# A change to a kernel

A Trainium2 kernel in raw Bass. Each change is traced through the code before it is run; then its result is given, and at the end why.

## The inputs

From the reference program:

~~~python
D_MODEL = 1024
BATCH = 1
SEQ = 512
DEPTH = 1
D_CONV = D_MODEL
CONV_K = 3
HEAD_DIM = 64
N_HEADS = D_MODEL // HEAD_DIM
N_KV_HEADS = 4
GROUP = N_HEADS // N_KV_HEADS
D_ATTN = N_HEADS * HEAD_DIM
D_KV = N_KV_HEADS * HEAD_DIM
WINDOW = 128
BLOCK = 128
ROPE_THETA = 10000.0
D_FF = 2816
N_MOD = 9
EPS = 1e-6
ADA_INIT = 0.5
NEG_INF = -1e30
IN_SPLITS = [D_CONV, D_CONV, D_CONV, D_ATTN, D_KV, D_KV, D_MODEL, D_MODEL]
IN_OFFSETS = [int(o) for o in np.cumsum(IN_SPLITS)[:-1]]
D_IN = int(sum(IN_SPLITS))
MEM_LEN = 256
MIX_WIDTH = D_MODEL
HGRN_WIDTH = MIX_WIDTH // 2
MLSTM_WIDTH = MIX_WIDTH - HGRN_WIDTH
HGRN_HEADS = 4
HGRN_HEAD_DIM = HGRN_WIDTH // HGRN_HEADS
MLSTM_HEADS = 4
MLSTM_HEAD_DIM = MLSTM_WIDTH // MLSTM_HEADS
CONV_WIDTH = 5
XATTN_HEADS = 4
XATTN_HEAD_DIM = D_MODEL // XATTN_HEADS
D_FF_2 = 4 * D_MODEL
CHUNK = 64
NORM_EPS = 1e-6
MLSTM_FGATE_BIAS = 3.0
D_IN_2 = 5 * HGRN_WIDTH + 4 * MLSTM_WIDTH + 4 * MLSTM_HEADS
_drawn_inputs = setup_inputs
def setup_inputs(seed=0):
    out = dict(first_inputs(seed))
    for name, value in second_inputs(seed + 1).items():
        if name != "x":
            out[name + "_2"] = value
    return out
def setup_inputs(seed=0):
    import zlib
    import numpy as np
    out = dict(_drawn_inputs(seed))
    spreads = {}
    factors = {'g_ffn1': 5.853,
     'sinks': 8.0,
     'g_ffn2': 6.203,
     'norm_xattn_2': 8.0,
     'norm_mem_2': 7.83,
     'hgrn_norm_2': 2.776,
     'mlstm_conv_b_2': 8.0,
     'mlstm_norm_2': 3.161,
     'norm_mlp_2': 6.451}
    for name, (base, spread) in spreads.items():
        noise = np.random.default_rng([zlib.crc32(name.encode()), seed]).standard_normal(out[name].shape)
        drawn = base * np.exp(spread * noise) if base else spread * noise
        out[name] = __import__('jax').numpy.asarray(drawn.astype(out[name].dtype))
    for name, factor in factors.items():
        out[name] = (out[name] * factor).astype(out[name].dtype)
    return out
~~~

## The kernel

This version passes the check below. Parts that the changes do not touch are left out, as marked.

~~~python
from contextlib import ExitStack
import numpy as np
import concourse.bass as bass
from concourse import mybir
ALU = mybir.AluOpType
ACT = mybir.ActivationFunctionType
AX_X = mybir.AxisListType.X
F32 = mybir.dt.float32
F32R = mybir.dt.float32r
U8 = mybir.dt.uint8
P = 128
S = 512
D = 1024
DC = D // P
NB = S // P
EPS = 1e-6
N_MOD = 9
N_ADA = N_MOD * DC
FF = 2816
FF_PARTS = (8, 8, 6)
HD = 64
N_KV = 4
N_Q = 16
MEM = 256
NH2 = 4
LEVELS = 7
ITEMS = 2 * LEVELS + 4
EVENTS = 3 + 2 * (LEVELS + 1)
ML_STEPS = 7
MLP_PARTS = 4
SCORE_SCALE = HD ** -0.5
XATTN_SCALE = (D // NH2) ** -0.5
MLSTM_SCALE = P ** -0.5
V_FFN_LEN = 2 * (FF // P) + len(FF_PARTS) * DC
V_MIX = V_FFN_LEN
V_CONV = V_MIX + 12
V_CP = V_CONV + 24
V_AP = V_CP + 16
V_WO = V_AP + 16
V_FFN = (0, V_WO + DC)
V_GATE = V_FFN[1] + V_FFN_LEN
V_HG = V_GATE + 1
V_ML = V_HG + 5 * NH2
V_WO2 = V_ML + 4 * NH2
V_XK = V_WO2 + DC
V_XV = V_XK + DC
V_XQ = V_XV + DC
V_XO = V_XQ + DC
V_MLP = V_XO + DC
V_END = V_MLP + 2 * MLP_PARTS * DC
ADA_HEAD_N = 2 * DC
ADA_TAIL = 4
ADA_PART = (16, 36, 56, 72)
PART_LEN = 44
def raw_of(v):
    if v >= V_FFN_LEN:
        return v + N_ADA
    part = v // 24
    base, k, gu = ADA_HEAD_N + PART_LEN * part, v - 24 * part, 2 * FF_PARTS[part]
    return base + 2 * k if k < gu + ADA_TAIL else base + gu + ADA_TAIL + k
def raw_of_ada(a):
    if a < ADA_HEAD_N:
        return a
    part = sum(a >= start for start in ADA_PART[1:])
    return ADA_HEAD_N + PART_LEN * part + 2 * (a - ADA_PART[part]) + 1
def chunks_of(v):
    return FF_PARTS[2] if any(base + 60 <= v < base + V_FFN_LEN for base in V_FFN) else DC
J_FFN = (0, 46)
J_Y, J_O, J_M = 22, 30, 38
J_Y2, J_XO, J_MLP = 68, 76, 84
N_FFN1, N_MIX, N_FFN2, N_FINAL, N_MIX2, N_MEM, N_XATTN, N_MLP, N_OUT = range(9)
def columns(*names):
    at, where = 0, {}
    for name, n in names:
        where[name] = at
        at += n
    return where, at
VEC, N_VEC = columns(("c", DC), ("b_ada", N_ADA), ("gain", 9 * DC), ("conv_w", 3 * DC), ("b_in", 36), ("b_gate", 2),
                     ("lb", 8), ("hgrn_g", NH2), ("mconv_w", 5 * DC), ("mconv_b", DC), ("mlstm_g", NH2),
                     ("sinks", N_Q))
CON, N_CON = columns(("ident", P), ("ones", P), ("rot", P), ("tri", 2 * P), ("win", 2 * P), ("sel", 8 * P))
SUM, NEG_MAX, SINK, DEN, RDEN, ROW_MAX = range(6)
def build(nc, x_in, mem_in, vec_in, con_in, rope_in, mask_in, w8_in, w6_in, out):
    with ExitStack() as ctx:
        def sb(name, shape, dt=F32):
            return ctx.enter_context(nc.sbuf_tensor(name, shape, dt))
        def sem(name):
            return ctx.enter_context(nc.semaphore(name))
        bank = [ctx.enter_context(nc.psum_tensor(f"bank{i}", [P, S], F32)) for i in range(8)]
# ... lines 90 to 119 left out
        WORK = 16100
        work = sb("work", [P, WORK])
        at = [0]
        def place(*shape):
            n = int(np.prod(shape))
            assert at[0] + n <= WORK, (at, n)
            a = work[:, at[0]:at[0] + n]
            at[0] += n
            return a.rearrange("p (a b) -> p a b", b=shape[1]) if len(shape) == 2 else a
# ... lines 129 to 173 left out
        def vcol(name, i=0, rows=P):
            return vec[0:rows, VEC[name] + i:VEC[name] + i + 1]
        def mod(kind, c):
            return mods[:, kind * DC + c:kind * DC + c + 1]
        SH = {N_FFN1: 0, N_MIX: 3, N_FFN2: 6}
        def shift(n, c):
            return mod(SH[n], c) if n in SH else zero_col[:, 0:1]
# ... lines 181 to 185 left out
        w_hi = sem("w_hi")
        w_split = sem("w_split")
        unit_done = sem("unit_done")
        evac = [sem(f"evac{i}") for i in range(2)]
# ... lines 190 to 218 left out
        def x_ready(eng, n, c):
            if n == N_FFN1:
                return eng.wait_ge(x_landed, 16)
            if n == N_MEM:
                return eng.wait_ge(mem_landed, 16)
            if n == N_MIX2:
                return eng.wait_ge(normed_done, DC * N_FINAL + c + 1)
            v = {N_MIX: V_MIX - DC, N_FFN2: V_WO, N_FINAL: V_GATE - DC, N_XATTN: V_WO2, N_MLP: V_XO,
                 N_OUT: V_END - DC}[n] + c
            eng.wait_ge(evac[v % 2], v // 2 + 1)
        def norm_src(n, c):
            return memT[:, c, :] if n == N_MEM else xT[:, c, :]
        def width(n):
            return MEM if n == N_MEM else S
        H_AT = {N_FFN1: 0, N_MIX: 8, N_FFN2: 16, N_MIX2: 24, N_MEM: 32, N_XATTN: 40, N_MLP: 48}
        def h_out(n, c):
            return (mem_hi[:, c, :], mem_lo[:, c, :]) if n == N_MEM else (hhi[:, c, :], hlo[:, c, :])
        def pairs(t, m):
            return t.rearrange("p (j a m) -> p j a m", a=2, m=m)
        def fsrc(s, dr, k):
            if k == 0:
                return s[f"f{dr}"]
            n = S >> k
            return fprod[dr][:, S - 2 * n:S - n]
        diag = scT[:, :].rearrange("p (b c) -> p b c", c=S + P)[:, :, 0:P]
        def slot_units(i):
            return range(V_CONV + 2 * i, V_CONV + 2 * i + 2) if i < 12 else range(V_CP + 4 * (i - 12), V_CP + 4 * (i - 11))
        def s_range(dr, b):
            if dr == 0:
                return b * P, S, sum(S - i * P for i in range(b))
            return 0, (b + 1) * P, sum((i + 1) * P for i in range(b))
        def unit_groups():
            out = []
            for h in range(NH2):
                nxt = range(V_HG + 5 * (h + 1), V_HG + 5 * (h + 2)) if h + 1 < NH2 else range(V_ML, V_ML + 4)
                out.append(("hg", h, list(nxt)))
            for h in range(NH2):
                out.append(("ml", h, list(range(V_ML + 4 * (h + 1), V_ML + 4 * (h + 2))) if h + 1 < NH2 else []))
            return out
        ITEM_SLOTS = [range(0, 4), range(4, 7), range(7, 10), range(10, 14), range(14, ITEMS)]
        @block.sync
        def _(sp):
            sp.dma_start(vec[:], vec_in).then_inc(small_in, 16)
            def load(u, w, kc=DC):
                src = w8_in if kc == DC else w6_in
                sp.dma_start(raw[u % 4][:, 0:kc * P], src[w]).then_inc(landed[u % 4], 16)
            user = {raw_of(v): (w_split, v + 1) for v in range(V_END)}
            user |= {raw_of_ada(a): (ada_step, DC * (a + 1)) for a in range(N_ADA)}
            def load_at(u, w, kc=DC):
                if u >= 4:
                    sp.wait_ge(*user[u - 4])
                load(u, w, kc)
            for u in range(4):
                load_at(u, u)
            with sp.Fori(1, ADA_HEAD_N // 4) as i:
                for k in range(4):
                    sp.wait_ge(ada_step, DC * (k - 3) + 4 * DC * i)
                    load(k, 4 * i + k)
            for part, kc in enumerate(FF_PARTS):
                v0, a0 = 24 * part, ADA_PART[part]
                u0 = raw_of(v0)
                for u in range(u0, u0 + 8):
                    load_at(u, u)
                with sp.Fori(1, kc // 2) as i:
                    for k in range(4):
                        sp.wait_ge(w_split, v0 + k - 1 + 4 * i)
                        load(u0 + 2 * k, u0 + 2 * k + 8 * i)
                        sp.wait_ge(ada_step, DC * (a0 + k - 1) + 4 * DC * i)
                        load(u0 + 2 * k + 1, u0 + 2 * k + 1 + 8 * i)
                for c in range(DC):
                    u = raw_of(v0 + 2 * kc + c)
                    load_at(u, u if kc == DC else c, kc)
                    if c < ADA_TAIL:
                        load_at(u + 1, u + 1 if kc == DC else u0 + 4 * kc + c)
            def run(v0, v1, w0, kc=DC):
                for k in range(4):
                    load_at(raw_of(v0 + k), w0 + k, kc)
                if v1 - v0 >= 8:
                    with sp.Fori(1, (v1 - v0) // 4) as i:
                        for k in range(4):
                            sp.wait_ge(w_split, v0 + k - 3 + 4 * i)
                            load(raw_of(v0 + k), w0 + k + 4 * i, kc)
                for k in range((v1 - v0) // 4 * 4, v1 - v0):
                    load_at(raw_of(v0 + k), w0 + k, kc)
            down2 = V_FFN[1] + 60
            row0 = raw_of(V_MIX) - DC
            run(V_MIX, down2, row0)
            run(down2, V_GATE, DC, FF_PARTS[2])
            run(V_GATE, V_END, row0 + down2 - V_MIX)
            sp.wait_ge(stored, 16 * DC)
        @block.gpsimd
        def _(pool):
            pool.dma_start(xT[:], x_in).then_inc(x_landed, 16)
            pool.dma_start(con[:], con_in).then_inc(con_landed, 16)
            pool.dma_start(rope, rope_in).then_inc(rope_in_s, 16)
            pool.dma_start(mask_f32, mask_in).then_inc(mask_landed, 16)
            for n in range(9):
                w = width(n)
                if n == N_MEM:
                    pool.wait_ge(op_ready, J_Y2 + DC)
                    pool.dma_start(memT, mem_in).then_inc(mem_landed, 16)
                for c in range(1, DC - 1):
                    pool.wait_ge(sq_done, DC * n + c + 1)
                    if c > 1:
                        pool.wait_ge(sq_added, (DC - 2) * n + c - 1)
                    nc.gpsimd.tensor_tensor(square_sum[:, 0:w], square_sum[:, 0:w], square[c % 2][:, 0:w],
                                            ALU.add).then_inc(sq_added, 1)
        @block.scalar
        def _(act):
            nxt = [0]
            def split(v, dv=0, u=None, du=0):
                kc = chunks_of(v)
                u = raw_of(v) if u is None else u
                act.wait_ge(landed[u % 4], 16 * (u // 4 + 1) + 16 * du)
                if v >= 2 or not isinstance(dv, int):
                    act.wait_ge(unit_done, v - 1 + 4 * dv)
                nc.scalar.activation(whi[v % 2][:, 0:kc * P], raw[u % 4][:, 0:kc * P], ACT.Copy).then_inc(w_hi, 1)
            def split_next(v):
                if nxt[0] <= v + 1 < V_END:
                    split(v + 1)
                    nxt[0] = v + 2
            def norm_square(n, c):
                w = width(n)
                x_ready(act, n, c)
                if c == 0 and n > 0:
                    act.wait_ge(sum_done, n)
                if c > 2:
                    act.wait_ge(sq_added, (DC - 2) * n + c - 2)
                dst = square_sum if c == 0 else square[c % 2]
                nc.scalar.activation(dst[:, 0:w], norm_src(n, c), ACT.Square).then_inc(sq_done, 1)
            def norm_stats(n, start=0):
                w = width(n)
                for c in range(start, DC):
                    norm_square(n, c)
                act.wait_ge(sum_done, n + 1)
                if n > 0:
                    act.wait_ge(normed_done, DC * n)
                nc.scalar.activation(rstd[:, 0:w], bank[4][:, 0:w], ACT.Ln, bias=eps_col[:, 0:1],
                                     scale=1.0 / D).then_inc(rstd_ln, 1)
                act.wait_ge(rstd_ln, n + 1)
                nc.scalar.activation(rstd[:, 0:w], rstd[:, 0:w], ACT.Exp, scale=-0.5).then_inc(rstd_done, 1)
            def norm_hi(n, free=None):
                w = width(n)
                for c in range(DC):
                    act.wait_ge(normed_done, DC * n + c + 1)
                    if free is not None and c == 0:
                        act.wait_ge(unit_done, free)
                    nc.scalar.activation(h_out(n, c)[0], normed[c % 2][:, 0:w], ACT.Identity,
                                         bias=shift(n, c)).then_inc(h_hi, 1)
            def operand_hi(j, c):
                nc.scalar.activation(ghi[:, c, :], opnd[j % 2][:], ACT.Copy).then_inc(op_hi, 1)
            def evacuate(v, out_ap, func, bias=None, scale=1.0, n=S):
                b = bank[v % 2][:, 0:n]
                if bias is None:
                    nc.scalar.activation(out_ap, b, func, scale=scale).then_inc(evac[v % 2], 1)
                else:
                    nc.scalar.activation(out_ap, b, func, bias=bias, scale=scale).then_inc(evac[v % 2], 1)
            def swiglu(f):
                base, j0 = V_FFN[f], J_FFN[f]
                for part, kc in enumerate(FF_PARTS):
                    v0, j1 = base + 24 * part, j0 + 8 * part
                    def body(i, last):
                        ru = 2 if f == 0 else 1
                        for k in range(2):
# ... lines 383 to 386 left out
                            if k == 0:
                                split(v + 2, i, raw_of(v + 2), ru * i)
                            elif not last:
                                split(v0, i + 1, raw_of(v0), ru * (i + 1))
                            else:
                                split(v + 2 + 4 * i)
                            act.wait_ge(evac[1], (v + 1) // 2 + 1 + 2 * i)
                            if isinstance(i, int):
                                g = slice(2 * i + k, 2 * i + k + 1)
                            else:
# ... lines 397 to 403 left out
                    for c in range(DC):
                        split(v0 + 2 * kc + c + 1)
                        if part == 2 and c > 0:
                            norm_square((N_MIX, N_FINAL)[f], c - 1)
                nxt[0] = base + V_FFN_LEN + 1
            act.wait_ge(small_in, 16)
            nc.scalar.activation(cact[:], vec[:, VEC["c"]:VEC["c"] + DC], ACT.Silu).then_inc(cact_ready, 1)
# ... lines 411 to 431 left out
            def step_exp(i, S_, n_keys_lo, sink):
                act.wait_ge(neg_max, i + 1)
                for hh in range(4):
                    ins = nc.scalar.activation(S_[i % 2][:, hh, n_keys_lo:], S_[i % 2][:, hh, n_keys_lo:], ACT.Exp,
                                               bias=stat[:, i % 2, NEG_MAX, hh:hh + 1],
                                               accum_out=stat[:, i % 2, SUM, hh:hh + 1])
                if sink:
                    act.wait_ge(sink_sum, i + 1)
                    ins = nc.scalar.activation(stat[:, i % 2, SINK, :], stat[:, i % 2, SINK, :], ACT.Exp)
                ins.then_inc(exp_done, 1)
            def step_turned(i, dst, kbs):
                act.wait_ge(turned, i + 1)
                if i > 0:
                    act.wait_ge(pv_done, i)
                for kb in kbs:
                    ins = nc.scalar.activation(dst[:, kb, :], bank[4 + kb][:], ACT.Copy)
                ins.then_inc(turned_out, 1)
            def kbs_of(i):
                return range(0 if i % 4 else 1, 2)
            def conv_unit(v):
                c, k = divmod(v - V_CONV, 3)
                split_next(v)
                if k == 0:
# ... lines 455 to 457 left out
                    elif c >= 2:
                        vp = V_CONV + 3 * (c - 2) + 1
                        act.wait_ge(evac[vp % 2], vp // 2 + 1)
                    evacuate(v, gate_in[c % 2][:], ACT.Copy)
# ... lines 462 to 464 left out
            def gate_unit(v, base):
                c, k = divmod(v - base, 2)
                split_next(v)
                if k == 0:
                    act.wait_ge(unit_done, v + 1)
                    if v >= V_CP + 4:
                        act.wait_ge(evac[(v - 3) % 2], (v - 3) // 2 + 1)
                    else:
                        vp = V_CONV + 3 * (6 + c) + 1
                        act.wait_ge(evac[vp % 2], vp // 2 + 1)
                    evacuate(v, gate_in[c % 2][:], ACT.Sigmoid)
# ... lines 476 to 505 left out
            norm_hi(N_MIX2)
            split_next(V_GATE)
            def b_in(i):
                return vcol("b_in", i)
            act.wait_ge(unit_done, V_GATE + 1)
            nc.scalar.activation(row["ig"][0:8, :], bank[V_GATE % 2][0:8, :], ACT.Identity,
                                 bias=vcol("b_gate", 0, 8)).then_inc(evac[V_GATE % 2], 1)
            nc.scalar.activation(row["z"][0:8, :], bank[2][0:8, :], ACT.Identity,
                                 bias=vcol("b_gate", 1, 8)).then_inc(gate_chain, 1)
# ... lines 515 to 559 left out
            def head_square(src):
                nc.scalar.activation(square[0][:], src, ACT.Square).then_inc(hsq_done, 1)
            def head_rstd(h):
                act.wait_ge(hsum_done, h + 1)
                nc.scalar.activation(rstd[:], bank[4][:], ACT.Ln, bias=eps_col[:, 0:1], scale=1.0 / P).then_inc(hln_done, 1)
                act.wait_ge(hln_done, h + 1)
                nc.scalar.activation(rstd[:], rstd[:], ACT.Exp, scale=-0.5).then_inc(hrs_done, 1)
            def head_hi(h):
                act.wait_ge(op_src, h + 1)
                nc.scalar.activation(ghi[:, h, :], opnd[h % 2][:], ACT.Copy).then_inc(op_hi, 1)
# ... lines 570 to 617 left out
            for c in range(DC):
                split_next(V_WO2 + c)
            norm_stats(N_MEM)
            norm_hi(N_MEM, V_WO2)
            for c in range(DC):
                v = V_XK + c
# ... lines 624 to 626 left out
            for c in range(DC):
                v = V_XV + c
                split_next(v)
                act.wait_ge(unit_done, v + 1)
# ... lines 631 to 633 left out
            norm_stats(N_XATTN)
            norm_hi(N_XATTN, V_XQ)
            for c in range(DC + 4):
                v = V_XQ + c
                if c < DC:
                    split_next(v)
# ... lines 640 to 655 left out
            def mlp(i, last):
                for c in range(DC):
                    v = V_MLP + c
                    split(v + 1, 4 * i, raw_of(v + 1), 4 * i)
                    act.wait_ge(unit_done, v + 1 + 16 * i)
                    nc.scalar.activation(gate_in[c % 2][:], bank[v % 2][:], ACT.Relu).then_inc(evac[v % 2], 1)
                    act.wait_ge(op_src, 8 + c + 1 + DC * i)
                    nc.scalar.activation(ghi[:, c, :], opnd[c % 2][:], ACT.Copy).then_inc(op_hi, 1)
                for c in range(DC):
                    v = V_MLP + DC + c
                    if c < DC - 1 or not last:
                        split(v + 1, 4 * i, raw_of(v + 1), 4 * i)
                    if last and c > 0:
                        norm_square(N_OUT, c - 1)
# ... lines 670 to 677 left out
        def _(dve):
            nxt = [0]
            def split(v, dv=0):
                kc = chunks_of(v)
                u = raw_of(v)
                dve.wait_ge(w_hi, v + 1 + 4 * dv)
                nc.vector.tensor_tensor(wlo[v % 2][:, 0:kc * P], raw[u % 4][:, 0:kc * P],
                                        whi[v % 2][:, 0:kc * P].bitcast(F32), ALU.subtract).then_inc(w_split, 1)
            def split_next(v):
                if nxt[0] <= v + 1 < V_END:
                    split(v + 1)
                    nxt[0] = v + 2
            def stt(out_ap, in0, scalar, in1, op0, op1):
                return nc.vector.scalar_tensor_tensor(out=out_ap, in0=in0, scalar=scalar, in1=in1, op0=op0, op1=op1)
            def norm(n):
                w = width(n)
                dve.wait_ge(rstd_done, n + 1)
                def rest(c):
                    dve.wait_ge(h_hi, H_AT[n] + c + 1)
                    hi, lo = h_out(n, c)
                    stt(lo, normed[c % 2][:, 0:w], shift(n, c), hi.bitcast(F32), ALU.add,
                        ALU.subtract).then_inc(h_ready, 1)
                for c in range(DC):
                    if n in H_AT:
                        if c >= 2:
                            rest(c - 2)
                        if H_AT[n] + c >= 2:
                            dve.wait_ge(h_ready, H_AT[n] + max(c - 1, 0))
                        dst = normed[c % 2][:, 0:w]
                    else:
                        dst = xT[:, c, :]
                    stt(dst, norm_src(n, c), gscale[:, n * DC + c:n * DC + c + 1], rstd[:, 0:w], ALU.mult,
                        ALU.mult).then_inc(normed_done, 1)
                if n in H_AT:
                    rest(DC - 2)
                    rest(DC - 1)
            def operand_lo(j, c, src=None, bufs=None):
                hi, lo = bufs or (ghi, glo)
                dve.wait_ge(op_hi, j + 1)
                nc.vector.tensor_tensor(lo[:, c, :], opnd[j % 2][:] if src is None else src,
                                        hi[:, c, :].bitcast(F32), ALU.subtract).then_inc(op_ready, 1)
            def residual(v, c, scale=None, dv=0):
                dve.wait_ge(unit_done, v + 1 + 4 * dv)
                if scale is None:
                    ins = nc.vector.tensor_tensor(xT[:, c, :], bank[v % 2][:], xT[:, c, :], ALU.add)
                else:
                    ins = stt(xT[:, c, :], bank[v % 2][:], scale, xT[:, c, :], ALU.mult, ALU.add)
                ins.then_inc(evac[v % 2], 1)
            def ada(a, da=0):
                u, acc = raw_of_ada(a), ada_acc[a % 4]
                straight = isinstance(da, int)
                dve.wait_ge(landed[u % 4], 16 * (u // 4 + 1) + (4 if a < ADA_HEAD_N else 8) * da)
                if a >= 4 or not straight:
                    dve.wait_ge(ada_done, a - 3 + da)
                for c in range(DC):
# ... lines 733 to 739 left out
            def take_mods(a0, a1, upto=None):
                dve.wait_ge(ada_done, upto or a1)
                nc.vector.tensor_tensor(mods[:, a0:a1], bank[7][:, a0:a1], vec[:, VEC["b_ada"] + a0:VEC["b_ada"] + a1],
                                        ALU.add).then_inc(mods_done, 1)
            def swiglu(f):
                base, j0 = V_FFN[f], J_FFN[f]
                for part, kc in enumerate(FF_PARTS):
                    v0, j1 = base + 24 * part, j0 + 8 * part
                    def body(i, last):
                        for k in range(2):
# ... lines 750 to 753 left out
                            if k == 0:
                                split(v + 2, i)
                            elif not last:
                                split(v0, i + 1)
                            else:
# ... lines 759 to 762 left out
                            dve.wait_ge(unit_done, v + 2 + 4 * i)
                            if j >= 2 or not isinstance(i, int) or i > 0:
                                dve.wait_ge(op_ready, j - 1 + 2 * i)
                            nc.vector.tensor_tensor(opnd[k][:], bank[1][:], gate_in[k][:], ALU.mult).then_inc(evac[1], 1)
                            dve.wait_ge(op_hi, j + 1 + 2 * i)
                            if isinstance(i, int):
                                g = slice(2 * i + k, 2 * i + k + 1)
                            else:
# ... lines 771 to 789 left out
                    if f == 0:
                        take_mods(max(3 * DC, ADA_PART[part]), ADA_PART[part + 1])
                nxt[0] = base + V_FFN_LEN + 1
            for t, val in ((zero_col, 0.0), (eps_col, EPS)):
                nc.vector.memset(t[:], val)
# ... lines 795 to 899 left out
            def take_output(i):
                g, n = divmod(i, 4)
                half = (g % 2) * HD
                dve.wait_ge(pv_done, i + 1)
                nc.vector.tensor_copy(qT[half:half + HD, 4 * (g // 2):4 * (g // 2) + 4, n * P:(n + 1) * P],
                                      bank[6][0:HD, :].rearrange("p (h q) -> p h q", q=P)).then_inc(pv_out, 1)
            def conv_unit(v):
                c, k = divmod(v - V_CONV, 3)
                split_next(v)
                cin = conv_in[c % 2]
# ... lines 910 to 971 left out
            norm(N_MIX2)
            split_next(V_GATE)
            for dr in range(2):
                for t in "qk":
# ... lines 976 to 978 left out
            dve.wait_ge(gate_chain, 4)
            dve.wait_ge(evac[V_GATE % 2], V_GATE // 2 + 1)
            R = {k: t[0:8, :] for k, t in row.items()}
            chain = [4]
            def link(ins):
                chain[0] += 1
                ins.then_inc(gate_chain, 1)
                dve.wait_ge(gate_chain, chain[0])
# ... lines 987 to 1017 left out
            def head_out(h, src, gname, gate):
                dve.wait_ge(hrs_done, h + 1)
                stt(normed[0][:], src, vcol(gname, h % NH2), rstd[:], ALU.mult, ALU.mult).then_inc(hnorm_t, 1)
                dve.wait_ge(hnorm_t, h + 1)
                nc.vector.tensor_tensor(opnd[h % 2][:], normed[0][:], gate, ALU.mult).then_inc(op_src, 1)
            def hg_out(h):
                vg = V_HG + 5 * h + 4
                dve.wait_ge(evac[vg % 2], vg // 2 + 1)
                dve.wait_ge(o2_done, h + 1)
                head_out(h, bank[6][:], "hgrn_g", hg[h % 2]["g"])
            def ml_out(h):
                vo = V_ML + 4 * h + 3
                dve.wait_ge(evac[vo % 2], vo // 2 + 1)
                head_out(NH2 + h, ml_h[0], "mlstm_g", ml[h % 2]["o"])
# ... lines 1032 to 1124 left out
                    ml_out(h - 1)
                    operand_lo(J_Y2 + NH2 + h - 1, NH2 + h - 1)
                if units:
                    group_unit(units.pop(0))
                def arg(y):
                    b, dr = divmod(y, 2)
                    t0, t1, _ = s_range(dr, b)
                    if y >= 2:
                        dve.wait_ge(s_mul, 8 * h + y - 1)
                    nc.vector.tensor_scalar(dmat[dr][:, t0:t1], neg_m[dr][:, t0:t1], acol[:, dr, b, 4 * dr + h:4 * dr + h + 1],
                                            0.0, ALU.add, ALU.min).then_inc(d_arg, 1)
                dve.wait_ge(qk_done, 2 * h + 2)
                dve.wait_ge(bc_out, 4 * h + 2)
                if h == 0:
                    dve.wait_ge(acol_done, 2)
                else:
                    dve.wait_ge(nd_done, 2 * h)
                arg(0)
                for y in range(2 * NB):
                    b, dr = divmod(y, 2)
                    t0, t1, at_ = s_range(dr, b)
                    if y + 1 < 2 * NB:
                        arg(y + 1)
                    dve.wait_ge(pair_done, NB * h + b + 1)
                    dve.wait_ge(d_exp, 8 * h + y + 1)
                    stt(sT[dr][:, at_:at_ + t1 - t0], bank[2 + b % 2][:, t0:t1], MLSTM_SCALE, dmat[dr][:, t0:t1],
                        ALU.mult, ALU.mult).then_inc(s_mul, 1)
                    dve.wait_ge(s_mul, 8 * h + y + 1)
                    d = at_ + b * P - t0
                    nc.vector.tensor_tensor(sT[dr][:, d:d + P], sT[dr][:, d:d + P], tri[:, dr, :], ALU.mult).then_inc(s_done, 1)
                    if y > 1 and y % 2 == 1 and units:
                        group_unit(units.pop(0))
                n_ = [ML_STEPS * h]
                def step(ins):
                    n_[0] += 1
                    ins.then_inc(ml_step, 1)
                    dve.wait_ge(ml_step, n_[0])
                for dr in range(2):
                    dve.wait_ge(abs_done, 2 * h + dr + 1)
                    dve.wait_ge(bc_out, 4 * h + 3 + dr)
                    step(nc.vector.tensor_tensor(dmat[dr], dmat[dr], em[dr], ALU.max))
                    step(nc.vector.reciprocal(ml_h[dr], dmat[dr]))
                    step(nc.vector.tensor_tensor(ml_h[dr], bank[6 + dr][:], ml_h[dr], ALU.mult))
                step(nc.vector.tensor_tensor(ml_h[0], ml_h[0], ml_h[1], ALU.add))
                if h == NH2 - 1:
                    ml_out(h)
                    operand_lo(J_Y2 + NH2 + h, NH2 + h)
            for c in range(DC):
                split_next(V_WO2 + c)
                residual(V_WO2 + c, c)
            norm(N_MEM)
            for c in range(DC):
                split_next(V_XK + c)
            for c in range(DC):
                split_next(V_XV + c)
                dve.wait_ge(vT_done, 10 + c + 1)
                nc.vector.tensor_copy(xv[:, :, c * P:(c + 1) * P],
                                      bank[6 + c % 2][:, 0:MEM].rearrange("p (a b) -> p a b", b=P)).then_inc(vtok_done, 1)
            norm(N_XATTN)
            def x_output(hh):
                dve.wait_ge(pv_done, 16 + hh + 1)
                for e in range(2):
                    nc.vector.tensor_copy(xq[:, 2 * hh + e, :], bank[6 + e][:]).then_inc(pv_out if e else x_half, 1)
            for c in range(DC + 4):
                if c < DC:
                    split_next(V_XQ + c)
                if c >= 2 and c % 2 == 0 and c < DC + 2:
                    softmax_first(16 + c // 2 - 1, x_prob, 0, False, XATTN_SCALE)
                if c >= 2 and c % 2 == 0 and c < DC + 2:
                    softmax_last(16 + c // 2 - 1, x_prob, 0, False)
                if c >= 5 and c % 2 == 1:
                    x_output((c - 5) // 2)
                    for e in range(2):
                        dve.wait_ge(pv_out, 16 + (c - 5) // 2 + 1)
                        operand_lo(J_XO + c - 5 + e, c - 5 + e, src=xq[:, c - 5 + e, :])
            for c in range(DC):
                split_next(V_XO + c)
                residual(V_XO + c, c)
            norm(N_MLP)
            def mlp(i, last):
                for c in range(DC):
                    v = V_MLP + c
                    split(v + 1, 4 * i)
                    dve.wait_ge(evac[v % 2], v // 2 + 1 + 8 * i)
                    dve.wait_ge(op_ready, J_MLP + c - 1 + DC * i)
                    nc.vector.tensor_tensor(opnd[c % 2][:], gate_in[c % 2][:], gate_in[c % 2][:], ALU.mult).then_inc(op_src, 1)
                    dve.wait_ge(op_hi, J_MLP + c + 1 + DC * i)
                    nc.vector.tensor_tensor(glo[:, c, :], opnd[c % 2][:], ghi[:, c, :].bitcast(F32),
                                            ALU.subtract).then_inc(op_ready, 1)
                for c in range(DC):
                    v = V_MLP + DC + c
                    if c < DC - 1 or not last:
                        split(v + 1, 4 * i)
                    residual(v, c, dv=4 * i)
            with dve.Fori(0, MLP_PARTS - 1) as i:
                mlp(i, False)
            mlp(MLP_PARTS - 1, True)
            norm(N_OUT)
        @block.tensor
        def _(pe):
            def unit(v, src, dv=0, n=S, first=None, rows=None):
                kc = chunks_of(v)
                hi, lo = src
                pe.wait_ge(w_split, v + 1 + 4 * dv)
                if v >= 2 or not isinstance(dv, int):
                    pe.wait_ge(evac[v % 2], v // 2 + 2 * dv)
                wh, wl = whi[v % 2], wlo[v % 2]
                outs = ((bank[v % 2], 0),) if rows is None else rows
                for dst, off in outs:
                    m = P if rows is None else 8
                    for c in range(kc):
                        if first is not None:
                            pe.wait_ge(first[0], first[1] + c + 1)
                        ws = slice(c * P + off, c * P + off + m)
                        nc.tensor.matmul(dst[0:m, 0:n], wh[:, ws], hi[:, c, :], start=c == 0, stop=False)
                        nc.tensor.matmul(dst[0:m, 0:n], wh[:, ws], lo[:, c, :], start=False, stop=False)
                        ins = nc.tensor.matmul(dst[0:m, 0:n], wl[:, ws], hi[:, c, :], start=False, stop=c == kc - 1)
                ins.then_inc(unit_done, 1)
            H, G, M = (hhi, hlo), (ghi, glo), (mem_hi, mem_lo)
            def ada(a, da=0):
                pe.wait_ge(ada_step, DC * (a + 1) + DC * da)
                col = slice(a + da, a + da + 1) if isinstance(da, int) else bass.ds(a + da, 1)
                nc.tensor.matmul(bank[7][:, col], ada_acc[a % 4], ones[:, 0:1], start=True,
                                 stop=True).then_inc(ada_done, 1)
            def norm_sum(n):
                w = width(n)
                pe.wait_ge(sq_added, (DC - 2) * (n + 1))
                nc.tensor.matmul(bank[4][:, 0:w], ones, square_sum[:, 0:w], start=True, stop=False)
                pe.wait_ge(sq_done, DC * (n + 1))
                nc.tensor.matmul(bank[4][:, 0:w], ones, square[1][:, 0:w], start=False, stop=True).then_inc(sum_done, 1)
            def swiglu(f):
                base, j0 = V_FFN[f], J_FFN[f]
                n = (N_FFN1, N_FFN2)[f]
                for part, kc in enumerate(FF_PARTS):
                    v0, j1, a0 = base + 24 * part, j0 + 8 * part, ADA_PART[part]
                    def body(i, first=None):
                        for k in range(4):
                            unit(v0 + k, H, i, first=first if k == 0 else None)
                            if f == 0 and (k >= 2 or not isinstance(i, int)):
                                ada(a0 + k - 2, 4 * i)
                    if f == 0:
                        pe.wait_ge(mods_done, (2, 6, 7)[part])
                    body(0, (h_ready, H_AT[n]) if part == 0 else None)
                    with pe.Fori(1, kc // 2) as i:
                        body(i)
                    if f == 0:
                        for a in range(a0 + 2 * kc - 2, a0 + 2 * kc):
                            ada(a)
                    for c in range(DC):
                        unit(v0 + 2 * kc + c, G, first=(op_ready, j1) if c == 0 else None)
                        if f == 0 and 2 <= c < 2 + ADA_TAIL:
                            ada(ADA_PART[part + 1] - ADA_TAIL + c - 2)
            pe.wait_ge(con_landed, 16)
            for a in range(4):
                ada(a)
            with pe.Fori(1, ADA_HEAD_N // 4) as i:
                for a in range(4):
                    ada(a, 4 * i)
            norm_sum(N_FFN1)
            swiglu(0)
            norm_sum(N_MIX)
            def rotate(j):
                v = V_MIX + j
                pe.wait_ge(evac[v % 2], v // 2 + 1)
                if j >= 2:
                    pe.wait_ge(rope_mul, 2 * (j - 1))
                nc.tensor.matmul(bank[2 + j % 2][:], rot, gate_in[j % 2][:], start=True, stop=True).then_inc(rot_done, 1)
            def turn_values(src, dst, nblk):
                for b in range(nblk):
                    ins = nc.tensor.transpose(dst[:, b * P:(b + 1) * P], src[:, b * P:(b + 1) * P], ident)
                ins.then_inc(vT_done, 1)
            for j in range(12):
                unit(V_MIX + j, H, first=(h_ready, H_AT[N_MIX]) if j == 0 else None)
                if 1 <= j <= 10:
                    rotate(j - 1)
                if j == 11:
                    v = V_MIX + 10
                    pe.wait_ge(evac[v % 2], v // 2 + 1)
                    turn_values(gate_in[0], bank[4], NB)
            def scores(i):
                g, n = divmod(i, 4)
                half, lo = (g % 2) * HD, (0 if n else P)
                if i > 0:
                    pe.wait_ge(masked, 2 * i)
                else:
                    pe.wait_ge(rope_done, 10)
                for hh in range(4):
                    ins = nc.tensor.matmul(bank[2 + hh // 2][:, (hh % 2) * 2 * P + lo:(hh % 2 + 1) * 2 * P],
                                           qT[half:half + HD, 4 * (g // 2) + hh, n * P:(n + 1) * P],
                                           kT[half:half + HD, g // 2, (n - 1) * P + lo:(n + 1) * P], start=True, stop=True)
                ins.then_inc(score_done, 1)
            def turn_probs(i, S_, kbs):
                pe.wait_ge(prob_done, i + 1)
                if i > 0:
                    pe.wait_ge(turned_out, i)
                for kb in kbs:
                    for hh in range(4):
                        ins = nc.tensor.transpose(bank[4 + kb][:, hh * P:(hh + 1) * P],
                                                  S_[i % 2][:, hh, kb * P:(kb + 1) * P], ident)
                ins.then_inc(turned, 1)
            def kbs_of(i):
                return range(0 if i % 4 else 1, 2)
            def values(i):
                g, n = divmod(i, 4)
                pe.wait_ge(turned_out, i + 1)
                if i > 0:
                    pe.wait_ge(pv_out, i)
                kbs = kbs_of(i)
                for kb in kbs:
                    ins = nc.tensor.matmul(bank[6][0:HD, :], v_tok[:, n - 1 + kb, g * HD:(g + 1) * HD], probT[:, kb, :],
                                           start=kb == kbs[0], stop=kb == 1)
                ins.then_inc(pv_done, 1)
            v = V_MIX + 11
            pe.wait_ge(evac[v % 2], v // 2 + 1)
            turn_values(gate_in[1], bank[5], NB)
            pe.wait_ge(vtok_done, 2)
            for i in range(16):
                scores(i)
                for a, v in enumerate(slot_units(i)):
                    if v < V_CP:
                        unit(v, H)
                    else:
                        unit(v, H if (v - V_CP) % 2 == 0 else G, first=(op_ready, J_Y) if v == V_CP + 1 else None)
                    if a == 0 and i > 0:
                        turn_probs(i - 1, prob, kbs_of(i - 1))
# ... lines 1350 to 1353 left out
            for c in range(2 * DC):
                unit(V_AP + c, H if c % 2 == 0 else G, first=(op_ready, J_O) if c == 1 else None)
            for c in range(DC):
                unit(V_WO + c, H, first=(op_ready, J_M) if c == 0 else None)
            norm_sum(N_FFN2)
            swiglu(1)
            norm_sum(N_FINAL)
            norm_sum(N_MIX2)
            unit(V_GATE, H, first=(h_ready, H_AT[N_MIX2]), rows=((bank[V_GATE % 2], 0), (bank[2], 8)))
            def group_unit(v, last=False):
                unit(v, H)
# ... lines 1365 to 1420 left out
            def head_sum(h):
                pe.wait_ge(hsq_done, h + 1)
                if NH2 - 1 <= h < 2 * NH2 - 1:
                    pe.wait_ge(vtok_done, 2 + h + 2)
                nc.tensor.matmul(bank[4][:], ones, square[0][:], start=True, stop=True).then_inc(hsum_done, 1)
# ... lines 1426 to 1432 left out
                        if sl == 0 and h > 0:
                            head_sum(h - 1)
                        hg_items(h, ITEM_SLOTS[sl])
                    pe.wait_ge(lev_taken, ITEMS * (h + 1))
                    if h > 0:
                        pe.wait_ge(hnorm_t, h)
                    for b in range(NB):
                        ins = nc.tensor.matmul(bank[6][:], s["v"][:, b * P:(b + 1) * P], scT[:, b * S:(b + 1) * S],
                                               start=b == 0, stop=b == NB - 1)
                    ins.then_inc(o2_done, 1)
                    if h == NH2 - 1:
                        head_sum(h)
                    continue
                s = ml[h % 2]
                for k in range(4):
                    r0 = (0, 32, 64, 96)[k]
                    if k > 0:
                        pe.wait_ge(bc_out, 4 * h + k)
                    elif h == 0:
                        pe.wait_ge(hnorm_t, NH2)
                    else:
                        pe.wait_ge(abs_done, 2 * h)
                    hd = h + 4 * (k % 2)
                    nc.tensor.matmul(bank[5][:], sel[r0:r0 + 8, hd, :], gate_rows[r0:r0 + 8, :], start=True,
                                     stop=True).then_inc(bc_done, 1)
                if h > 0:
                    head_sum(NH2 + h - 1)
                if units:
                    group_unit(units.pop(0))
                pe.wait_ge(qk_done, 2 * h + 2)
                for b in range(NB):
                    if b >= 2:
                        pe.wait_ge(s_mul, 8 * h + 2 * (b - 1))
                    elif h > 0:
                        pe.wait_ge(abs_done, 2 * h)
                    nc.tensor.matmul(bank[2 + b % 2][:], ml_k[:, b * P:(b + 1) * P], ml_q[:], start=True,
                                     stop=True).then_inc(pair_done, 1)
                    if b > 0 and units:
                        group_unit(units.pop(0))
                pe.wait_ge(s_done, 8 * h + 8)
                pe.wait_ge(bc_out, 4 * h + 4)
                if h > 0:
                    pe.wait_ge(ml_step, ML_STEPS * h)
                for dr in range(2):
                    order = range(NB) if dr == 0 else range(NB - 1, -1, -1)
                    for which in range(2):
                        dst = bank[(6, 7)[dr]] if which == 0 else bank[(5, 3)[dr]]
                        for k, b in enumerate(order):
                            t0, t1, at_ = s_range(dr, b)
                            lhs = s["v"][:, b * P:(b + 1) * P] if which == 0 else ones
                            ins = nc.tensor.matmul(dst[:, t0:t1], lhs, sT[dr][:, at_:at_ + t1 - t0], start=k == 0,
                                                   stop=k == NB - 1)
                    ins.then_inc(nd_done, 1)
                if h == NH2 - 1:
                    head_sum(NH2 + h)
            def x_turn(c):
                v = V_XV + c
                pe.wait_ge(evac[v % 2], v // 2 + 1)
                if c >= 2:
                    pe.wait_ge(vtok_done, 10 + c - 1)
                turn_values(x_vT[c % 2], bank[6 + c % 2], 2)
            for c in range(DC):
                unit(V_WO2 + c, G, first=(op_ready, J_Y2) if c == 0 else None)
            norm_sum(N_MEM)
            for c in range(2 * DC):
                unit(V_XK + c, M, n=MEM, first=(h_ready, H_AT[N_MEM]) if c == 0 else None)
                if c > DC:
                    x_turn(c - DC - 1)
            x_turn(DC - 1)
            norm_sum(N_XATTN)
            for c in range(DC + 4):
                if c < DC:
                    unit(V_XQ + c, H, first=(h_ready, H_AT[N_XATTN]) if c == 0 else None)
                if c >= 2 and c % 2 == 0 and c < DC + 2:
                    hh = c // 2 - 1
                    v = V_XQ + c - 1
                    pe.wait_ge(evac[v % 2], v // 2 + 1)
                    pe.wait_ge(evac[(v - 1) % 2], (v - 1) // 2 + 1)
                    pe.wait_ge(masked, 2 * (16 + hh))
                    for n in range(NB):
                        for e in range(2):
                            ins = nc.tensor.matmul(bank[2 + n // 2][:, (n % 2) * 2 * P:(n % 2 + 1) * 2 * P],
                                                   xq[:, 2 * hh + e, n * P:(n + 1) * P], xk[:, 2 * hh + e, :],
                                                   start=e == 0, stop=e == 1)
                    ins.then_inc(score_done, 1)
                if c >= 3 and c % 2 == 1 and c < DC + 3:
                    turn_probs(16 + (c - 3) // 2, x_prob, range(2))
                if c >= 4 and c % 2 == 0:
                    hh = c // 2 - 2
                    pe.wait_ge(turned_out, 16 + hh + 1)
                    pe.wait_ge(pv_out, 16 + hh)
                    for e in range(2):
                        for kb in range(2):
                            ins = nc.tensor.matmul(bank[6 + e][:], xv[:, kb, (2 * hh + e) * P:(2 * hh + e + 1) * P],
                                                   x_probT[:, kb, :], start=kb == 0, stop=kb == 1)
                    ins.then_inc(pv_done, 1)
            for c in range(DC):
                unit(V_XO + c, G, first=(op_ready, J_XO) if c == 0 else None)
            norm_sum(N_MLP)
            def mlp(i, first):
                for c in range(DC):
                    unit(V_MLP + c, H, 4 * i, first=first if c == 0 else None)
                for c in range(DC):
                    unit(V_MLP + DC + c, G, 4 * i, first=(op_ready, J_MLP + DC * i) if c == 0 else None)
            mlp(0, (h_ready, H_AT[N_MLP]))
            with pe.Fori(1, MLP_PARTS) as i:
                mlp(i, None)
            norm_sum(N_OUT)
def constants():
    con = np.zeros((P, N_CON), np.float32)
    i = np.arange(P)
    con[i, CON["ident"] + i] = 1
    con[:, CON["ones"]:CON["ones"] + P] = 1
    for half in (0, HD):
        k = half + np.arange(HD // 2)
        con[k + HD // 2, CON["rot"] + k] = -1
        con[k, CON["rot"] + k + HD // 2] = 1
    con[:, CON["tri"]:CON["tri"] + P] = i[:, None] <= i[None, :]
    con[:, CON["tri"] + P:CON["tri"] + 2 * P] = i[:, None] >= i[None, :]
    diff = P + i[:, None] - np.arange(2 * P)[None, :]
    con[:, CON["win"]:CON["win"] + 2 * P] = np.where((diff >= 0) & (diff < P), 0, -1e30)
    for base in (0, 32, 64, 96):
        for r in range(8):
            con[base + r, CON["sel"] + r * P:CON["sel"] + (r + 1) * P] = 1
    mask = np.zeros((P, 2 * LEVELS, P), np.float32)
    for m in range(LEVELS):
        same = (i[:, None] >> (m + 1)) == (i[None, :] >> (m + 1))
        late = (i >> m) & 1
        mask[:, 2 * m] = same & (late[:, None] == 0) & (late[None, :] == 1)
        mask[:, 2 * m + 1] = same & (late[:, None] == 1) & (late[None, :] == 0)
    inv = 1.0 / (np.float32(10000.0) ** (np.arange(0, HD, 2, dtype=np.float32) / HD))
    ang = (np.arange(S, dtype=np.float32)[:, None] * inv.astype(np.float32)[None, :]).T
    rope = np.stack([np.tile(np.cos(ang), (4, 1)), np.tile(np.sin(ang), (4, 1))], axis=1)
    return con, np.ascontiguousarray(rope, dtype=np.float32), mask
def tiles(w):
    k, n = w.shape
    return w.reshape(k // P, P, n // P, P).transpose(2, 1, 0, 3).reshape(n // P, P, k)
def feature_major(x):
    t, d = x.shape
    return np.ascontiguousarray(x.reshape(t, d // P, P).transpose(2, 1, 0))
def in_turn(*units):
    return np.stack(units, axis=1).reshape(-1, *units[0].shape[1:])
def pack(a):
    heads = np.array([[4 * (2 * m + half) + j for half in range(2)] for m in range(2) for j in range(4)]).ravel()
    order = (heads[:, None] * HD + np.arange(HD)).ravel()
    def swiglu(w_gu, w_down):
        gu = in_turn(tiles(w_gu[:, :FF]), tiles(w_gu[:, FF:]))
        out, at = [], 0
        for kc in FF_PARTS:
            out.append((gu[2 * at:2 * (at + kc)], tiles(w_down[at * P:(at + kc) * P])))
            at += kc
        return out
    ada = tiles(a["w_ada"][0])
    w8, w6 = [ada[:ADA_HEAD_N]], []
    for part, (gu, down) in enumerate(swiglu(a["w1_gu"][0], a["w1_down"][0])):
        own = ada[ADA_PART[part]:ADA_PART[part + 1]]
        w8.append(in_turn(gu, own[:len(gu)]))
        tail = own[len(gu):]
        if part < 2:
            w8 += [in_turn(down[:ADA_TAIL], tail), down[ADA_TAIL:]]
        else:
            w8.append(tail)
            w6.append(down)
    w_in = a["w_in"][0]
    b, c, u, q, k, v, zc, za = np.split(w_in, np.cumsum([D, D, D, D, 256, 256, D]), axis=1)
    w8 += [tiles(q[:, order]), tiles(k), tiles(v), in_turn(tiles(c), tiles(u), tiles(b)),
           in_turn(tiles(zc), tiles(a["w_conv_proj"][0])), in_turn(tiles(za), tiles(a["w_attn_proj"][0][order])),
           tiles(a["w_out"][0])]
    for gu, down in swiglu(a["w2_gu"][0], a["w2_down"][0]):
        w8.append(gu)
        (w8 if down.shape[2] == D else w6).append(down)
    w_in = a["w_in_2"][0]
    gates = np.zeros((D, P), np.float32)
    gates[:, :16] = w_in[:, 36 * P:]
    t = tiles(w_in[:, :36 * P]).reshape(9, 4, P, D)
    w8 += [tiles(gates), t[:5].transpose(1, 0, 2, 3).reshape(-1, P, D), t[5:].transpose(1, 0, 2, 3).reshape(-1, P, D),
           tiles(a["w_out_2"][0]), tiles(a["w_xkv_2"][0]), tiles(a["w_xq_2"][0]), tiles(a["w_xo_2"][0])]
    up = tiles(a["w_up_2"][0])
    for part in range(MLP_PARTS):
        w8 += [up[part * DC:(part + 1) * DC], tiles(a["w_down_2"][0][part * D:(part + 1) * D])]
    return np.concatenate(w8), np.concatenate(w6)
def pack_vectors(a):
    def cols(x):
        return x.reshape(-1, P).T
    vec = np.zeros((P, N_VEC), np.float32)
    gains = [a[n].reshape(-1) for n in ("g_ffn1", "g_mix", "g_ffn2", "g_final", "norm_mix_2", "norm_mem_2",
                                        "norm_xattn_2", "norm_mlp_2", "norm_final_2")]
    b_in = a["b_in_2"][0]
    for name, x in (("c", cols(a["c"])), ("b_ada", cols(a["b_ada"])), ("gain", cols(np.concatenate(gains))),
                    ("conv_w", cols(a["conv_w"])), ("b_in", cols(b_in[:36 * P])),
                    ("b_gate", b_in[36 * P:].reshape(2, 8).T), ("lb", cols(a["hgrn_lb_logits_2"])),
                    ("hgrn_g", cols(a["hgrn_norm_2"])), ("mconv_w", cols(a["mlstm_conv_w_2"])),
                    ("mconv_b", cols(a["mlstm_conv_b_2"])), ("mlstm_g", cols(a["mlstm_norm_2"])),
                    ("sinks", np.broadcast_to(a["sinks"].reshape(1, N_Q), (P, N_Q)))):
        vec[:x.shape[0], VEC[name]:VEC[name] + x.shape[1]] = x
    return vec
def kernel(**inputs):
    import concourse.bacc as bacc
    from concourse.bass_utils import run_bass_kernel_spmd
    a = {k: np.asarray(v) for k, v in inputs.items()}
    con, rope, mask = constants()
# ... lines 1634 to 1637 left out
    args = [nc.dram_tensor(n, x.shape, mybir.dt.from_np(x.dtype), kind="ExternalInput").ap() for n, x in arrays.items()]
    args.append(nc.dram_tensor("y_t", (P, DC, S), F32, kind="ExternalOutput").ap())
# ... lines 1640 to 1643 left out
~~~

## The check

Each version is built for the chip and then run in the instruction-level simulator with its race detector on. The run must end, and the outputs must be finite and agree with the reference within bounds. A version can fail by a data race, a semaphore race, a deadlock, NaN or inf, wrong values, a read of memory that it has not written, or a refusal by the build. The simulator fills memory that was never written with NaN and refuses most reads of bytes that still belong to an earlier tile.

## Change 1, to the kernel above

~~~diff
--- before.py
+++ after.py
@@ -1222,12 +1222,16 @@
             norm(N_OUT)
         @block.tensor
         def _(pe):
+            early = range(V_FFN_LEN - 1), range(V_CONV, V_FFN[1] - 1), range(V_FFN[1], V_GATE - 1), range(V_WO2, V_XV), range(V_XQ, V_MLP + 2 * DC - 1)
+            def ready(v, dv):
+                pe.wait_ge(w_split, v + 1 + 4 * dv)
+                if v >= 2 or not isinstance(dv, int):
+                    pe.wait_ge(evac[v % 2], v // 2 + 2 * dv)
             def unit(v, src, dv=0, n=S, first=None, rows=None):
                 kc = chunks_of(v)
                 hi, lo = src
-                pe.wait_ge(w_split, v + 1 + 4 * dv)
-                if v >= 2 or not isinstance(dv, int):
-                    pe.wait_ge(evac[v % 2], v // 2 + 2 * dv)
+                if not any(v - 1 in r for r in early):
+                    ready(v, dv)
                 wh, wl = whi[v % 2], wlo[v % 2]
                 outs = ((bank[v % 2], 0),) if rows is None else rows
                 for dst, off in outs:
@@ -1235,6 +1239,8 @@
                     for c in range(kc):
                         if first is not None:
                             pe.wait_ge(first[0], first[1] + c + 1)
+                        if c == kc - 1 and any(v in r for r in early):
+                            ready(v + 1, dv)
                         ws = slice(c * P + off, c * P + off + m)
                         nc.tensor.matmul(dst[0:m, 0:n], wh[:, ws], hi[:, c, :], start=c == 0, stop=False)
                         nc.tensor.matmul(dst[0:m, 0:n], wh[:, ws], lo[:, c, :], start=False, stop=False)
@@ -1530,6 +1536,8 @@
                 unit(V_XO + c, G, first=(op_ready, J_XO) if c == 0 else None)
             norm_sum(N_MLP)
             def mlp(i, first):
+                if first is None:
+                    ready(V_MLP, 4 * i)
                 for c in range(DC):
                     unit(V_MLP + c, H, 4 * i, first=first if c == 0 else None)
                 for c in range(DC):
~~~

### Trace

1. Hunks.
 - Hunk 1 adds `early`, five ranges of unit numbers, and `ready(v, dv)`, which holds the two waits (`w_split`, `evac[v % 2]`). `unit` calls it only when `v - 1` is not in `early`.
 - Hunk 2: in chunk `kc - 1`, a unit in `early` calls `ready(v + 1, dv)`.
 - Hunk 3: `mlp` calls `ready(V_MLP, 4 * i)` when `first is None`.
 - No buffer, bank, shape or increment changes. Semaphores touched: `w_split`, `evac[0]`, `evac[1]`.

2. Does every unit still have its waits? V_FFN_LEN = 44 + 24 = 68, so the first range is 0..66. Unit 0 calls `ready(0)` and units 1..67 are covered by their predecessors. V_MIX has 67 before it, not in `early`, so it waits itself. V_CONV, V_FFN[1], V_GATE, V_WO2 and V_XQ also have predecessors outside the ranges. V_XV is covered by V_XV-1, and V_XV+1 waits itself. Coverage is complete in straight code.

3. Swiglu loops, part 0. `body(0)` at k=3 waits `ready(4, 0)`: w_split 5, evac[0] 2. Trip i=1, k=0 is `unit(0, dv=1)`, which waits the same 5 and 2. At i=1, k=3 the wait is w_split 9, evac[0] 4, as unit 8 needs. Last trip i=3 gives w_split 17, evac[0] 8, exactly unit 16, the first down unit. In part 1, v0=24 has 23 in `early`, so trip i relies on k=3 of the trip before: `ready(28, i-1)` gives 29 + 4(i-1) = 25 + 4i. Equal. Part 2 has kc = 6 and three trips; the last asks 48+12+1 = 61, for unit 60. Correct.

4. MLP loop. For i=0, V_XO+7 calls `ready(V_MLP, 0)`. For i≥1 the predecessor is V_MLP+15, not in `early`; hunk 3 waits w_split V_MLP+1+16i and evac V_MLP//2+8i, the old values. Inside, `ready(v + 1, 4 * i)` uses the same factor. This closes.

5. Can the earlier wait deadlock? Unit v now needs split v+1 and the evacuation of v-1 before it finishes. Activation's split of v+1 waits `unit_done, v - 1 + 4 * dv` for its own v, so it needs unit v-1, not unit v. It must also be issued before anything that waits for unit v or for later PE work.
 - MLP: Activation runs `split(v + 1, ...)` before `act.wait_ge(unit_done, ...)`. Vector runs `split(v + 1, 4 * i)` before its evac wait, and in the down half before `residual`. Closed.
 - V_WO2, V_XO: `split_next` precedes `residual` on Vector; closed there.
 - V_XK: Vector's splits have no waits beside their own `w_hi`, and V_XK+7 needs only split V_XV and the evacuation of V_XK+6. Closed.

6. XQ, where attention shares the queue. At c=2 Vector splits XQ3, then `softmax_first(16)` needs scores that PE issues after XQ2. XQ2 needs split XQ3, already issued. At c=5 Vector splits XQ6, then `x_output(0)` needs pv_done 17, issued by PE at c=4. At c=7 split V_XO precedes `x_output(1)`, whose product comes at c=6. Activation also begins with `split_next(V_XQ + c)`. No cycle appears.

7. V_XV would be different: Vector splits c+1, then waits `vT_done` for c, issued after unit c+1, which would want split c+2. That cycle is real, but the range ends at V_XV, so these units keep the old wait.

8. Adaptive part of swiglu 0. Vector's `ada(a)` waits `ada_done, a - 3`, so ada a-4 must have run. PE issues ada a0+j after unit v0+j+2 at the latest, so that one runs after unit v0+j-2 at the latest, several units behind the split now wanted. The `take_mods` at the part's end follows the part's units; its last ada is at down c=5. Printed waits form no cycle; Vector's down loop and part of `body` are left out.

9. Conv and gate region. PE runs scores(i), the first unit, turn_probs(i-1), then further units. The printed `conv_unit` and `gate_unit` begin with `split_next(v)` before waiting for unit v. If the loops took `step_turned(i-1)` before the first unit, a cycle would arise, but those calling loops are left out, so this remains open. V_MIX, and V_GATE up to V_WO2, are excluded.

10. Data hazards. PE executes the waits in program order, so a wait before the last chunk of v precedes every matmul of v+1 that reads whi/wlo or writes the bank. Values and start/stop flags are unchanged.

11. Forecast: a pass. The riskiest access is unit v+1's read of `whi`/`wlo` without its own wait, closed by `ready(v + 1, dv)` and, at the MLP wrap, `ready(V_MLP, 4 * i)`. The remaining risk is a deadlock in the unseen attention ordering.

Verdict before the run: it passes the check (chance of passing: 83 in 100).

### Result

The version passed the check.

## Why change 1 passed

A near version deadlocked:

~~~text
DeadlockException: Deadlock detected!
simulate(): machine quiescent with 14 timeline(s) still parked — deadlock:
  The program has branches, so an instruction said to be still to come may never run.
  Core 0: PE is stuck at I-16950 (EventSemaphore, just before kernel.py:1245): w_split (Sem111) is 353 and must be >= 354. Everything found on this core that adds to it has run; DVE I-7930 (TensorTensor, kernel.py:684) is the last in program order.
  Core 0: ACT is stuck at I-3328 (EventSemaphore, just before kernel.py:348): evac0 (Sem1
~~~

From that version to this one:

~~~diff
--- before.py
+++ after.py
@@ -1223,5 +1223,5 @@
         @block.tensor
         def _(pe):
-            early = range(V_FFN_LEN - 1), range(V_CONV, V_FFN[1] - 1), range(V_FFN[1], V_GATE - 1), range(V_WO2, V_XV), range(V_XQ, V_END - 1)
+            early = range(V_FFN_LEN - 1), range(V_CONV, V_FFN[1] - 1), range(V_FFN[1], V_GATE - 1), range(V_WO2, V_XV), range(V_XQ, V_MLP + 2 * DC - 1)
             def ready(v, dv):
                 pe.wait_ge(w_split, v + 1 + 4 * dv)
@@ -1537,4 +1537,6 @@
             norm_sum(N_MLP)
             def mlp(i, first):
+                if first is None:
+                    ready(V_MLP, 4 * i)
                 for c in range(DC):
                     unit(V_MLP + c, H, 4 * i, first=first if c == 0 else None)
~~~

V_END - V_MLP is 64 units, run as four trips of the 16-unit `mlp` body; V_MLP is 289 and V_END is 353.

The place most likely to break is the end of that body, unit number V_MLP+15 = 304. Only while a trip follows does another split exist: Vector runs `if c < DC - 1 or not last: split(v + 1, 4 * i)`, so the last trip makes none there. The near version's range, up to `V_END - 1`, held 304. In the last trip `ready(v + 1, dv)` then asked w_split for 305+1+48 = 354, one more than the 353 splits that exist. The message prints those figures: "353 and must be >= 354". The Activation wait on evac0 is likely `norm_square(N_OUT, ...)` waiting for the last residual, which needs that unfinished unit; the message is cut there.

This version ends the range at `V_MLP + 2 * DC - 1`, so 304 asks for nothing. Unit V_MLP still skips its own wait, since 288 is in `early`; `if first is None: ready(V_MLP, 4 * i)` restores it on trips 1 to 3.

The rule, from the code and the message: a wait moved ahead must name an increment some instruction still makes.

The trace in hindsight. Step 4 decided it: 304 is "not in `early`", and hunk 3 restores w_split 290+16i and evac[1] 144+8i for trips 1 to 3. It did not work out that including 304 would demand a 354th split. The recounted numbers hold, among them 61 for unit 60 in step 3 and the real V_XV cycle in step 7. Step 5 closes V_XO and V_XK although part of Activation's code there is left out; steps 8 and 9 also rest on left-out loops and say so. The pass settles those ordering doubts for the simulator's run; a chip was not run.

To carry over. When a semaphore wait for the next unit is moved into the current one, check the final unit of the last loop trip, where no next increment may exist, and the loop wrap, where the next trip's first unit may lose its wait.
